# A change to a kernel

A Trainium2 kernel in raw Bass. Each change is traced through the code before it is run; then its result is given, and at the end why.

## The inputs

From the reference program:

~~~python
D_MODEL = 1024
BATCH = 1
SEQ = 512
DEPTH = 1
DEC_BATCH = 8
DEC_SEQ = 1
PAST_LEN = 4096
PAGE_SIZE = 128
N_META = 16
POOL_WIDTH = D_MODEL // 2
POOL_WINDOWS = (2, 4, 8, 16)
N_POOL_GROUPS = len(POOL_WINDOWS)
POOL_GROUP = POOL_WIDTH // N_POOL_GROUPS
POOL_STATE = max(POOL_WINDOWS) - 1
HEAD_DIM = 64
N_HEADS = (D_MODEL // 2) // HEAD_DIM
N_KV_HEADS = 2
GQA_GROUP = N_HEADS // N_KV_HEADS
ATTN_WIDTH = N_HEADS * HEAD_DIM
KV_WIDTH = N_KV_HEADS * HEAD_DIM
MIX_WIDTH = POOL_WIDTH + ATTN_WIDTH
IN_WIDTH = POOL_WIDTH + ATTN_WIDTH + 2 * KV_WIDTH
WINDOW = 128
BLOCK = 128
ROPE_DIM = HEAD_DIM // 4
ROPE_THETA = 500000.0
D_FF = ((8 * D_MODEL // 3 + 127) // 128) * 128
EPS = 1e-6
SCALE = HEAD_DIM ** -0.5
NEG_INF = -1e30
kernel_name = 'hymba_pool_swa_sink_macaron_step'
_drawn_inputs = setup_inputs
def setup_inputs(seed: int = 0) -> dict:
    key = jax.random.key(seed)
    ks = jax.random.split(key, 24)
    nrm = lambda k, shape, scale: scale * jax.random.normal(k, shape, jnp.float32)
    gain = lambda k, shape: 1.0 + 0.05 * jax.random.normal(k, shape, jnp.float32)
    n_win = min(WINDOW, PAST_LEN)
    return {
        'x_prompt': nrm(ks[0], (BATCH, SEQ, D_MODEL), 1.0),
        'x_sample': nrm(ks[1], (DEC_BATCH, DEC_SEQ, D_MODEL), 1.0),
        'state_pool': nrm(ks[2], (DEPTH, DEC_BATCH, POOL_STATE, POOL_WIDTH), 1.0),
        'cache_k': nrm(ks[3], (DEPTH, DEC_BATCH, n_win, N_KV_HEADS, HEAD_DIM), 1.0),
        'cache_v': nrm(ks[4], (DEPTH, DEC_BATCH, n_win, N_KV_HEADS, HEAD_DIM), 1.0),
        'meta_tokens': nrm(ks[5], (N_META, D_MODEL), 1.0),
        'ffn1_norm': gain(ks[6], (DEPTH, D_MODEL)),
        'ffn1_w_gate': nrm(ks[7], (DEPTH, D_MODEL, D_FF), D_MODEL ** -0.5),
        'ffn1_w_up': nrm(ks[8], (DEPTH, D_MODEL, D_FF), D_MODEL ** -0.5),
        'ffn1_w_down': nrm(ks[9], (DEPTH, D_FF, D_MODEL), D_FF ** -0.5),
        'mix_norm': gain(ks[10], (DEPTH, D_MODEL)),
        'w_in': nrm(ks[11], (DEPTH, D_MODEL, IN_WIDTH), D_MODEL ** -0.5),
        'q_norm': gain(ks[12], (DEPTH, HEAD_DIM)),
        'k_norm': gain(ks[13], (DEPTH, HEAD_DIM)),
        'attn_sinks': nrm(ks[14], (DEPTH, N_HEADS), 1.0),
        'pool_w': nrm(ks[15], (DEPTH, N_POOL_GROUPS, POOL_GROUP, POOL_GROUP), POOL_GROUP ** -0.5),
        'pool_scale': gain(ks[16], (DEPTH, POOL_WIDTH)),
        'w_out': nrm(ks[17], (DEPTH, MIX_WIDTH, D_MODEL), MIX_WIDTH ** -0.5),
        'ffn2_norm': gain(ks[18], (DEPTH, D_MODEL)),
        'ffn2_w_gate': nrm(ks[19], (DEPTH, D_MODEL, D_FF), D_MODEL ** -0.5),
        'ffn2_w_up': nrm(ks[20], (DEPTH, D_MODEL, D_FF), D_MODEL ** -0.5),
        'ffn2_w_down': nrm(ks[21], (DEPTH, D_FF, D_MODEL), D_FF ** -0.5),
    }
def setup_inputs(seed=0):
    import zlib
    import numpy as np
    out = dict(_drawn_inputs(seed))
    spreads = {}
    factors = {'q_norm': 8.0, 'attn_sinks': 8.0, 'ffn2_norm': 3.401}
    for name, (base, spread) in spreads.items():
        noise = np.random.default_rng([zlib.crc32(name.encode()), seed]).standard_normal(out[name].shape)
        drawn = base * np.exp(spread * noise) if base else spread * noise
        out[name] = __import__('jax').numpy.asarray(drawn.astype(out[name].dtype))
    for name, factor in factors.items():
        out[name] = (out[name] * factor).astype(out[name].dtype)
    return out
~~~

## The kernel

This version passes the check below. Parts that the changes do not touch are left out, as marked.

~~~python
import math
from contextlib import ExitStack
import numpy as np
import concourse.bass as bass
from concourse import mybir
ALU = mybir.AluOpType
ACT = mybir.ActivationFunctionType
F32 = mybir.dt.float32
F32R = mybir.dt.float32r
BF16 = mybir.dt.bfloat16
AX = mybir.AxisListType.X
P = 128
D = 1024
KD = D // P
F = 2816
KF = F // P
META, SEQ, NDEC = 16, 512, 8
TP = META + SEQ
NT = TP + NDEC
NH_ALL = NT // 2
NOUT = SEQ + NDEC
NH_OUT = NOUT // 2
HD = 64
HEADS, KVH = 8, 2
GQ = HEADS // KVH
WIN = 128
POOLW = 512
NG = 4
WINDOWS = (2, 4, 8, 16)
STATE = 15
BLKS = 6
PAD = (-META) % P
NBLK = (PAD + TP) // P
QT = SEQ // P
PAST = 4096
ROPE = HD // 4
# ... lines 37 to 40 left out
N_GAIN = G_K + 1
C_SINK = N_GAIN
C_DSINK = C_SINK + HEADS
C_IDENT = C_DSINK + 1
N_FIXED = C_IDENT + P
RAW = 3
PLAIN = (4, 1)
PARTS = ((4, 7, 7), (7, 7, 7))
TILES = (8, 7, 7)
AT = (0, 8, 15)
KC = KD // 2
BLK = KC * P
IN_UNITS, OUT_UNITS = 10, KD
U_A1 = 0
U_B1 = U_A1 + 2 * PLAIN[0]
U_IN = U_B1 + 3 * KD
U_OUT = U_IN + IN_UNITS
U_A2 = U_OUT + OUT_UNITS
U_B2 = U_A2 + 2 * PLAIN[1]
U_END = U_B2 + 3 * KD
PROD = {"P1": (0, 0), "P7": (1, 5), "P6": (2, 6), "P2": (3, 2), "P5": (4, 4), "P3": (5, 3), "P4": (6, 1)}
# ... lines 62 to 70 stand in the diff
    for b in (U_B1, U_B2):
        if b <= u < b + 3 * KD:
# ... lines 73 to 76 left out
def product_no(s, p, i, name):
    n, at = PARTS[s][p], 7 * unit_no(s, p)
# ... lines 79 to 88 left out
def build(nc, a):
    ctx = ExitStack()
    at = [0]
    base = (nc.sbuf_base + 31) // 32 * 32
    ARENA = (nc.sbuf_usable_end - base) // 32 * 32 - 32
    ctx.enter_context(nc.sbuf_tensor("arena", [P, ARENA // 4], F32))
    def place(name, shape, dt=F32, offset=None):
        size = int(np.prod(shape[1:])) * (2 if dt == BF16 else 4)
        size = (size + 31) // 32 * 32
        o = at[0] if offset is None else offset
        if offset is None:
            at[0] += size
            assert at[0] <= ARENA, (name, at[0])
        return nc.alloc_sbuf_tensor_at(name, list(shape), dt, offset=base + o), o + size
    xT, _ = place("xT", [P, KD, NT])
    xhi_at = at[0]
    xhi7, _ = place("xhi7", [P, KC, 7 * NH_ALL], F32R)
    xlo_at = at[0]
    xlo7, _ = place("xlo7", [P, KC, 7 * NH_ALL], F32R)
    xfull, _ = place("xfull", [P, KC, 7 * NH_ALL], offset=xlo_at)
    xhi, xhi_end = place("xhi", [P, KD, NT], F32R, offset=xhi_at)
    xlo, xlo_end = place("xlo", [P, KD, NT], F32R, offset=xlo_at)
    h_at = at[0]
    hhi, _ = place("hhi", [P, TILES[0], NT], F32R)
    hlo, _ = place("hlo", [P, TILES[0], NT], F32R)
# ... lines 114 to 117 left out
    wlo7, _ = place("wlo7", [P, 3, 7, BLK], F32R, offset=w_at)
    whi7_at = at[0]
    whi7, _ = place("whi7", [P, 2, 7, BLK], F32R)
# ... lines 121 to 123 left out
    wlo, o = place("wlo", [P, 2, KD, P], F32R, offset=o)
    assert o <= whi7_at
    rstd, _ = place("rstd", [P, NT])
# ... lines 127 to 137 stand in the diff
    ones, _ = place("ones", [P, 1])
    headsel, _ = place("headsel", [P, 2])
    nrm, _ = place("nrm", [P, 2, 2 * BLKS])
    qnrm, _ = place("qnrm", [P, 2, GQ * QT * KVH])
    dnrm, _ = place("dnrm", [HD, 2])
    eps64, _ = place("eps64", [P, 1])
    identb, _ = place("identb", [P, P], BF16)
    maskb, _ = place("maskb", [P, 2, 2 * P], BF16)
    eps, _ = place("eps", [P, 1])
    warm, _ = place("warm", [P, 1])
    dsum, _ = place("dsum", [P, NDEC])
    small, _ = place("small", [P, 2, 32])
    nsink, _ = place("nsink", [P, HEADS + 1])
    ngain, _ = place("ngain", [P, 3 * KD])
    gains, sink, ident = fixed[:, 0:N_GAIN], fixed[:, C_SINK:C_DSINK], fixed[:, C_IDENT:N_FIXED]
# ... lines 153 to 157 left out
    mhi, o = place("mhi", [P, KD, NOUT], F32R, offset=o)
    mlo, o = place("mlo", [P, KD, NOUT], F32R, offset=o)
    assert o <= h_end
# ... lines 161 to 167 stand in the diff
    sinT, o = place("sinT", [P, NT], offset=o)
    dq, o = place("dq", [P, NDEC, KVH, GQ], offset=o)
    assert o <= h_at
    o = whi7_at
    ckT, o = place("ckT", [P, NDEC, P], offset=o)
    cv, o = place("cv", [P, NDEC, P], offset=o)
    stT, o = place("stT", [P, NG, NDEC, STATE + 1], offset=o)
    kT, o = place("kT", [P, PAD + NT], offset=o)
# ... lines 176 to 178 left out
    up, o = place("up", [P, 2, 16 + NT], offset=o)
    wsum, o = place("wsum", [P, 2, 16 + NT], offset=o)
    dprobT, o = place("dprobT", [P, HD], offset=o)
    dprob, o = place("dprob", [HD, P], offset=o)
    assert o <= w_end, (o, w_end)
# ... lines 184 to 195 stand in the diff
    ps = ctx.enter_context(nc.psum_tensor("ps", [P, 8, 512], F32))
# ... lines 197 to 204 stand in the diff
        return ps[:, xbank(s, p, i), 0:n]
    def pair_bank(s, p, i, n):
        return ps[:, xbank(s, p, i) + 1, 0:n]
    def single_bank(n):
        return ps[:, 4, 0:n]
    def sem(name):
        return ctx.enter_context(nc.semaphore(name))
# ... lines 212 to 217 left out
    unit_done = sem("unit_done")
    evacuated = sem("evacuated")
# ... lines 220 to 232 left out
    nsum_filled = sem("nsum_filled")
    root_ready = sem("root_ready")
    inv_ready = sem("inv_ready")
# ... lines 236 to 240 left out
    zg_ready = sem("zg_ready")
    partner_there = [sem("partner_there0"), sem("partner_there1")]
    zsq_read = sem("zsq_read")
    cos_ready = sem("cos_ready")
    sin_ready = sem("sin_ready")
    rot_ready = sem("rot_ready")
# ... lines 247 to 250 left out
    dq_ready = sem("dq_ready")
    dscores_filled = sem("dscores_filled")
# ... lines 253 to 258 stand in the diff
    pooled = sem("pooled")
    phi_ready = sem("phi_ready")
    plo_ready = sem("plo_ready")
    step = sem("step")
    newk_placed = sem("newk_placed")
# ... lines 264 to 266 left out
    prob_ready = sem("prob_ready")
    probs_turned = sem("probs_turned")
    probT_ready = sem("probT_ready")
    attended = sem("attended")
    ohi_ready = sem("ohi_ready")
    olo_ready = sem("olo_ready")
    dnmax_ready = sem("dnmax_ready")
    dexp_ready = sem("dexp_ready")
    dprob_ready = sem("dprob_ready")
    dohi_ready = sem("dohi_ready")
    dolo_ready = sem("dolo_ready")
# ... lines 278 to 311 left out
    E_MIX = E_B1 + 3 * KD
# ... lines 313 to 317 left out
    E_USE = {u: E_MIX + i for i, u in enumerate(PAIR_USES)}
    before = {}
    for i, u in enumerate(PAIR_USES):
        prev = [v for v in PAIR_USES[:i] if pair_of[v] == pair_of[u]]
        before[u] = E_USE[prev[-1]] + 1 if prev else E_MIX - 1 + pair_of[u]
    filled = {u: i + 1 for i, u in enumerate(extra)}
# ... lines 324 to 332 left out
    def x_pair(t, d, n):
        return t[:, d // 2, (d % 2) * 2 * n:(d % 2 + 1) * 2 * n]
# ... lines 335 to 351 stand in the diff
    @block.sync
    def _(sp):
        def load(c, src, at):
# ... lines 355 to 403 left out
        for dst, src in ((cosT[:], a["cos"]), (sinT[:], a["sin"]), (ckT[:], a["ck"]), (cv[:], a["cv"]),
                         (stT[:], a["state"]), (poolw[:], a["pool_w"])):
# ... lines 406 to 410 left out
        last = slice(PAD + TP - WIN, PAD + TP)
# ... lines 412 to 423 left out
        sp.wait_ge(pooled, NG)
        sp.dma_start(a["o_pp"], ulast[:]).then_inc(mix_sent, 16)
        sp.dma_start(a["o_ps"], stT[:]).then_inc(mix_sent, 16)
        for d in range(3, KD):
            load(U_OUT + d, a["w_out"], d * KD * P)
            if d == 4:
                sp.wait_ge(mix_sent, 16 * 6)
                sp.wait_ge(unit_done, U_OUT + 2)
# ... lines 432 to 436 left out
        for p in (1, 2):
            later_units(1, p, U_B2 + p * KD - 1)
# ... lines 439 to 445 stand in the diff
                kk = at(k) if at else k
                if wait_k:
                    wait_k(k)
                for w, lo in ((whi, 0), (whi, 1), (wlo, 0)):
# ... lines 450 to 457 stand in the diff
        def x_split(n):
            return lambda k, lo, h: x_pair(xlo7 if lo else xhi7, k, n)[:, h * n:(h + 1) * n]
        def columns(hi, lo_t, c0, n):
            return lambda k, lo, h: (lo_t if lo else hi)[:, k, c0 + h * n:c0 + (h + 1) * n]
# ... lines 462 to 466 left out
        def early(c, dst, pairs, n, wait, first=False, last=False):
# ... lines 468 to 488 left out
        def norm_spread(i, c0, n, inv):
            pe.wait_ge(inv_ready, inv)
            for b, (h, o) in enumerate(blocks(c0, n)):
                last = nc.tensor.transpose(nsum[:, h, o:o + P], nrm[:, 1, b:b + 1].to_broadcast([P, P]), ident[:, :])
            last.then_inc(spread, 1)
        def plain_products_1():
# ... lines 495 to 522 left out
            for f in (2, 3):
                for j in range(2):
                    pe.wait_ge(evacuated, E_A1 + 2 * f + j - (3 if f == 2 else 1))
                    plain(2 * f + j, pair[j])
        def plain_products_2():
# ... lines 528 to 530 left out
            def plain(j, ks=None, wait_k=None):
                if ks is None or ks[0] == 0:
                    pe.wait_ge(evacuated, E_A2 + j - 1)
                product(U_A2 + j, pair[j], KD, x_split(n), n, wait_k, ks, chunk)
# ... lines 535 to 541 stand in the diff
            n = STAGES[s]["n"]
            block, slot = PROD[name]
            dst = (chain_bank(s, p, i, n) if name in ("P1", "P6", "P5", "P3") else
                   pair_bank(s, p, i, n) if name in ("P7", "P4") else single_bank(n))
            first = name in ("P1", "P7", "P2")
            for pr in range(KC):
                cols = slice(pr * P, (pr + 1) * P)
# ... lines 549 to 604 left out
        def down(s, p, d, ks=None):
# ... lines 606 to 643 left out
        def project(m, ks=None, wait_k=None):
            name = MIX[m]
            if ks is None or ks[0] == 0:
                pe.wait_ge(evacuated, before[name])
            q = name[0] == "q"
            n = NH_OUT if q else NH_ALL
            product(U_IN + m, pair[pair_of[name]], KD, columns(xhi, xlo, META if q else 0, n), n, wait_k, ks)
        def k_sums():
            pe.wait_ge(zg_ready, 1)
# ... lines 653 to 657 left out
            last.then_inc(nsum_filled, 1)
        def k_spread():
            pe.wait_ge(inv_ready, 3)
            for b, (h, o) in enumerate(blocks(0, NH_ALL)):
                src = knrm[:, b, :]
                last = nc.tensor.transpose(nsum[:, h, o:o + P], src, ident[:, :])
            last.then_inc(spread, 1)
# ... lines 665 to 683 stand in the diff
        project(0, None, x_there)
        norm_sums(1, 0, NH_ALL)
        project(1, [0])
# ... lines 687 to 694 left out
        pe.wait_ge(evacuated, E_USE["v"] + 1)
        pe.wait_ge(pads_zero, 2)
        for b in range(NBLK):
            nc.tensor.transpose(flat[:, b * P:(b + 1) * P], vT[:, b * P:(b + 1) * P], ident[:, :])
# ... lines 699 to 713 stand in the diff
        def pool_map(g):
            dst = use(f"P{g}")
            pe.wait_ge(pooled, g + 1)
            for s in range(2):
                last = nc.tensor.matmul(dst[:, s, 0:NH_OUT], poolw[:, g, :], gate[:, s * NH_OUT:(s + 1) * NH_OUT],
# ... lines 719 to 736 stand in the diff
                                 maskb[:, min(t, 1):min(t, 1) + 1, :].to_broadcast([P, 2, 2 * P]), start=True,
                                 stop=False, skip_group_check=True)
            for k in (0, 2, 1, 3):
                g, j = head_of(i, k)
                rows = slice(g * HD, (g + 1) * HD)
# ... lines 742 to 745 left out
        def turn_probs(i):
            pe.wait_ge(prob_ready, i + 1)
            for b in range(2):
                for j in range(GQ):
                    last = nc.tensor.transpose(banks_of[i % 3][:, b, j * P:(j + 1) * P], prob[:, i % 2, j, b * P:(b + 1) * P],
# ... lines 751 to 757 stand in the diff
                    last = nc.tensor.matmul(banks_of[i % 3][g * HD:(g + 1) * HD, 0, 0:2 * P],
                                            tok[:, (t + b) * P + g * HD:(t + b) * P + (g + 1) * HD],
# ... lines 760 to 842 stand in the diff
        for p in range(3):
            part(1, p)
    @block.scalar
    def _(act):
# ... lines 847 to 849 left out
        def split_hi(c):
# ... lines 851 to 854 left out
            nc.scalar.copy(whi[:, c % 2, 0:t, :], raw[:, c % RAW, 0:t, :]).then_inc(whi_ready, 1)
# ... lines 856 to 1041 left out
        def split_next(m):
            split_hi(U_IN + m + 2)
        def spread_z(x):
            c0, n = (0, NH_ALL) if x == 0 else (META, NH_OUT)
            act.wait_ge(evacuated, E_USE[MIX[x + (x > 0)]] + 1)
# ... lines 1047 to 1056 stand in the diff
            if x:
                sq_x = nc.scalar.activation(dzsq[:, :, x - 1], gate[:, TP:NT], ACT.Square)
            sq_x.then_inc(zg_ready, 1)
            act.wait_ge(zg_ready, x + 1)
            act.wait_ge(pads_zero, 5)
            half = ROPE // 2
            for h in range(0, P, HD):
                for to, src in ((h, h + half), (h + half, h)):
                    act.dma_start(partner[to:to + half, x % 2, c0:c0 + 2 * n],
                                  zg[src:src + half, x % 2, c0:c0 + 2 * n]).then_inc(partner_there[x % 2], 16)
        def exps(i):
            act.wait_ge(nmax_ready, i + 1)
            if i >= 2:
                act.wait_ge(probs_turned, i - 1)
            s = i % 2
            for j in range(GQ):
                nc.scalar.activation(prob[:, s, j, :], banks_of[i % 3][:, j // 2, (j % 2) * 2 * P:(j % 2 + 1) * 2 * P],
                                     ACT.Exp, scale=qscale(i, j), bias=small[:, s, 4 + j:5 + j],
                                     accum_out=small[:, s, 12 + j:13 + j])
            nc.scalar.activation(small[:, s, 16:20], small[:, s, 8:12], ACT.Exp).then_inc(exp_ready, 1)
        def out_probT(i):
# ... lines 1078 to 1088 stand in the diff
        def pool_hi(g):
            act.wait_ge(evacuated, E_USE[f"P{g}"] + 1)
            nc.scalar.copy(mhi[:, g, :], pooled_out[:, :]).then_inc(phi_ready, 1)
        split_next(0)
        spread_z(0)
        split_next(1)
        root(nrm[:, 0, :], nsum[:, 0, 0:2 * BLKS], HD, 3).then_inc(root_ready, 1)
        split_next(2)
# ... lines 1097 to 1138 stand in the diff
            x_hi(x_pair(xhi7, d, NH_OUT), d, 2, META, NH_OUT)
            square(2, d, META, NH_OUT)
# ... lines 1141 to 1159 left out
    def _(dve):
# ... lines 1161 to 1295 left out
        def invert(i, dst, src):
            dve.wait_ge(root_ready, i)
            nc.vector.reciprocal(dst, src).then_inc(inv_ready, 1)
# ... lines 1299 to 1431 left out
        def split_next(m):
            split_lo(U_IN + m + 2)
# ... lines 1434 to 1441 left out
        def rotate(x):
            c0, n = (0, NH_ALL) if x == 0 else (META, NH_OUT)
            cols = slice(c0, c0 + 2 * n)
            if x:
                dve.wait_ge(rot_ready, x)
            dve.wait_ge(partner_there[x % 2], 16 * 2 * KVH * (x // 2 + 1))
            nc.vector.tensor_tensor(sq[:, cols], partner[:, x % 2, cols], sinT[:, cols], ALU.mult
                                    ).then_inc(sin_ready, 1)
            if x == 0:
                dve.wait_ge(rot_ready, 1)
                dve.wait_ge(spread, 3)
                nc.vector.tensor_tensor(halves(kT[:, PAD:PAD + NT], n), halves(hid[:, cols], n), nsum[:, :, 0:n],
                                        ALU.mult).then_inc(qk_ready, 1)
# ... lines 1455 to 1469 left out
        def pool_out(g):
            dve.wait_ge(pair_filled, filled[f"P{g}"])
            if g:
                dve.wait_ge(plo_ready, g)
            nc.vector.tensor_scalar(halves(pooled_out[:, :], NH_OUT), pair[0][:, :, 0:NH_OUT],
                                    gains[:, G_POOL + g:G_POOL + g + 1], None, ALU.mult).then_inc(evacuated, 1)
        def take_u(g):
            if g >= 2:
                dve.wait_ge(pair_filled, filled[f"P{g - 2}"])
                dve.wait_ge(summed, summed_at[g - 2])
            scaled(6 + g, up[:, g % 2, 16:16 + NT], 0, NH_ALL)
        def maxima(i):
            s = i % 2
            dve.wait_ge(scored, KVH * (i + 1))
            sc = banks_of[i % 3].rearrange("p s (j k) -> p (s j) k", k=2 * P)
            chain(nc.vector.tensor_reduce(small[:, s, 0:4], sc, AX, ALU.max))
            chain(nc.vector.tensor_tensor(two_by_two(small[:, s, 28:32]), two_by_two(small[:, s, 0:4]), qscale(i),
                                          ALU.mult))
            chain(nc.vector.scalar_tensor_tensor(out=two_by_two(small[:, s, 4:8]), in0=two_by_two(small[:, s, 28:32]),
                                                 scalar=-1.0, in1=step_sinks(nsink[:, 0:HEADS], i), op0=ALU.mult,
                                                 op1=ALU.min))
            nc.vector.tensor_tensor(two_by_two(small[:, s, 8:12]), two_by_two(small[:, s, 4:8]), step_sinks(sink, i),
                                    ALU.add).then_inc(nmax_ready, 1)
        def normalise(i):
            s = i % 2
            dve.wait_ge(exp_ready, i + 1)
            chain(nc.vector.tensor_tensor(small[:, s, 20:24], small[:, s, 12:16], small[:, s, 16:20], ALU.add))
            chain(nc.vector.reciprocal(small[:, s, 24:28], small[:, s, 20:24]))
            for j in range(GQ):
                last = nc.vector.tensor_scalar(prob[:, s, j, :], prob[:, s, j, :], small[:, s, 24 + j:25 + j], None,
# ... lines 1500 to 1506 stand in the diff
                                    mhi[:, c:c + 2, t * P:(t + 1) * P].bitcast(F32), ALU.subtract
                                    ).then_inc(olo_ready, 1)
# ... lines 1509 to 1512 left out
        dve.wait_ge(root_ready, 3)
        chain(nc.vector.reciprocal(nrm[:, 1, :], nrm[:, 0, :]))
        nc.vector.tensor_copy(knrm[:, :, :].rearrange("p b (g e) -> p (b g) e", g=KVH),
                              nrm[:, 1, :].rearrange("p (c o) -> p c o", o=1).to_broadcast([P, KVH * BLKS, HD])
                              ).then_inc(inv_ready, 1)
# ... lines 1518 to 1524 left out
        nc.vector.tensor_copy(tok[:, vals], tokps[:, vals]).then_inc(tok_ready, 1)
        nc.vector.tensor_copy(tok[0:NDEC, new], tokps[0:NDEC, new]).then_inc(tok_ready, 1)
# ... lines 1527 to 1609 stand in the diff
            nc.vector.tensor_tensor(x_d, outpair[d % 2][:, :, 0:NH_OUT], x_d, ALU.add).then_inc(evacuated, 1)
            split_lo(U_OUT + d + 2)
# ... lines 1612 to 1618 left out
            if d % 2:
                t_lo(1, d // 2, NH_OUT)
# ... lines 1621 to 1627 stand in the diff
        plain_hid(1, 0, pair[1])
        hid_lo(1, 0, 0)
# ... lines 1630 to 1632 left out
    def _(pool):
        pool.wait_ge(unit_done, U_IN)
        nc.gpsimd.memset(kT[:, 0:PAD], 0.0).then_inc(pads_zero, 1)
        nc.gpsimd.memset(vT[:, 0:PAD], 0.0).then_inc(pads_zero, 1)
        nc.gpsimd.memset(up[:, :, 0:16], 0.0).then_inc(pads_zero, 1)
# ... lines 1638 to 1654 stand in the diff
                src = dst
        pool.wait_ge(pads_zero, 4)
        pool.wait_ge(mixin_loaded, 16 * 6)
        for x in range(5):
            cols = slice(0 if x == 0 else META, NT)
            pool.wait_ge(zg_ready, x + 1)
            if x == 1:
# ... lines 1662 to 1669 stand in the diff
            nc.gpsimd.tensor_tensor(dst, hid[:, cols], sq[:, cols], ALU.add).then_inc(rot_ready, 1)
            pool.wait_ge(rot_ready, x + 1)
        pool.wait_ge(pads_zero, 6)
        for g in range(KVH):
            rows = slice(g * HD, (g + 1) * HD)
            nc.gpsimd.tensor_copy(dq[rows, :, g, :], qT[rows, :, SEQ:NOUT].rearrange("p j b -> p b j")
                                  ).then_inc(dq_ready, 1)
            pool.wait_ge(dq_ready, g + 1)
        def pool_lo(g):
# ... lines 1679 to 1696 stand in the diff
    eye = np.eye(P, dtype=np.float32)
    half = ROPE // 2
# ... lines 1699 to 1716 left out
    src = lambda name, *shape: _np.asarray(inputs[name]).reshape(shape)
# ... lines 1718 to 1743 left out
        both = [units(src(f"ffn{i}_w_{w}", D, F), KD, 1) for w in ("gate", "up")]
        both = _np.concatenate(both, 2).reshape(P, KF, 2, KC, 2, P)
# ... lines 1746 to 1764 left out
~~~

## The check

Each version is built for the chip and then run in the instruction-level simulator with its race detector on. The run must end, and the outputs must be finite and agree with the reference within bounds. A version can fail by a data race, a semaphore race, a deadlock, NaN or inf, wrong values, a read of memory that it has not written, or a refusal by the build. The simulator fills memory that was never written with NaN and refuses most reads of bytes that still belong to an earlier tile.

## Change 1, to the kernel above

~~~diff
--- before.py
+++ after.py
@@ -62,9 +62,9 @@
 FIRST_STEP = ("P1", "P7", "P6", "P2", "P5")
 LATER_STEP = ("P1", "P7", "P3", "P6", "P4", "P2", "P5")
 MIX = ["k", "v", "q0", "q1", "q2", "q3", "u0", "u1", "u2", "u3"]
-PAIR_USES = ["k", "v", "q0", "q1", "q2", "q3", "u0", "u1", "P0", "u2", "P1", "u3", "P2", "so", "P3"]
-PAIR1 = {"v", "q1", "q3", "u1"}
-NORM_AT = (1, 2, 5)
+PAIR_USES = ["k", "v", "q0", "q1", "q2", "q3", "u0", "u1", "P0", "u2", "P1", "u3", "P2", "P3"]
+PAIR1 = {"v", "q1", "q3"}
+NORM_AT = (1, 2, 6)
 SQSUM_AT = (0, KD - 1, 2 * (KD - 1))
 WARM = 7
 def tiles_of(u):
@@ -127,11 +127,14 @@
     gate, _ = place("gate", [P, NT])
     act_gate, _ = place("act_gate", [P, NT])
     hid, _ = place("hid", [P, NT])
+    upn_at = at[0]
     upn, _ = place("upn", [P, NT])
     p1c, _ = place("p1c", [P, NH_ALL])
     u2c, _ = place("u2c", [P, 2, NH_ALL])
     u4c, _ = place("u4c", [P, NH_ALL])
-    t4, _ = place("t4", [P, KC, NH_ALL])
+    t4, t4_end = place("t4", [P, KC, NH_ALL])
+    prob, prob_end = place("prob", [P, 2, GQ, 2 * P], offset=upn_at)
+    assert prob_end <= t4_end
     sq, _ = place("sq", [P, NT])
     sqsum, _ = place("sqsum", [P, NT])
     fixed, _ = place("fixed", [P, N_FIXED])
@@ -161,7 +164,6 @@
     zg, o = place("zg", [P, 2, NT], offset=xhi_end)
     zsq, o = place("zsq", [P, 2, NT], offset=o)
     partner, o = place("partner", [P, 2, NT], offset=o)
-    prob, _ = place("prob", [P, 2, GQ, 2 * P], offset=xhi_end)
     assert o <= xlo_at
     qT, o = place("qT", [P, GQ, NOUT], offset=xlo_end)
     cosT, o = place("cosT", [P, NT], offset=o)
@@ -184,12 +186,12 @@
     o = w_at
     tok, o = place("tok", [P, (NBLK + 1) * P], offset=o)
     knrm, _ = place("knrm", [P, BLKS, P], offset=o)
-    dscore, _ = place("dscore", [HD, P], offset=o)
     probT, o = place("probT", [P, 2, GQ * P], offset=o)
     dscoreT, o = place("dscoreT", [P, HD], offset=o)
     dout, o = place("dout", [P, NDEC, GQ], offset=o)
     dsmall, o = place("dsmall", [HD, 8], offset=o)
     dzsq, o = place("dzsq", [P, NDEC, GQ], offset=o)
+    dscore, o = place("dscore", [HD, P], offset=o)
     assert o <= raw_at
     ybuf, _ = place("ybuf", [P, 2, NOUT], offset=xhi_at)
     pooled_out = act_gate[:, 0:NOUT]
@@ -197,8 +199,8 @@
     pair = [ps[:, 0:2, :], ps[:, 2:4, :]]
     nsum = ps[:, 4:6, :]
     turn = ps[:, 6:8, :]
-    banks_of = [ps[:, 2:4, :], ps[:, 4:6, :], ps[:, 6:8, :]]
-    outpair = [ps[:, 0:2, :], ps[:, 6:8, :]]
+    banks_of = [nsum, turn, pair[1]]
+    outpair = pair
     def xbank(s, p, i):
         return 0 if (PARTS[s][p] - 1 - i) % 2 else 6
     def chain_bank(s, p, i, n):
@@ -253,6 +255,8 @@
     dscores_kept = sem("dscores_kept")
     dprobs_filled = sem("dprobs_filled")
     dprobs_kept = sem("dprobs_kept")
+    douts_filled = sem("douts_filled")
+    douts_kept = sem("douts_kept")
     warmed = sem("warmed")
     pair_filled = sem("pair_filled")
     summed = sem("summed")
@@ -335,17 +339,18 @@
     def tokens(t, pr, slot, n, slots=1):
         return t[:, pr, slot * n:(slot + slots) * n]
     def head_of(i, k):
-        return k // 2, 2 * (i % 2) + k % 2
+        return k // 2, 2 * (i // QT) + k % 2
     def two_by_two(v):
         return v.rearrange("p (g j) -> p g j", g=KVH)
     def step_sinks(v, i):
-        return two_by_two(v)[:, :, 2 * (i % 2):2 * (i % 2) + 2]
+        return two_by_two(v)[:, :, 2 * (i // QT):2 * (i // QT) + 2]
     def qscale(i, k=None):
         if k is not None:
             g, j = head_of(i, k)
-            c = (j * QT + i // 2) * KVH + g
+            c = (j * QT + i % QT) * KVH + g
             return qnrm[:, 1, c:c + 1]
-        return qnrm[:, 1, :].rearrange("p (j t g) -> p g j t", j=GQ, t=QT)[:, :, 2 * (i % 2):2 * (i % 2) + 2, i // 2]
+        return qnrm[:, 1, :].rearrange("p (j t g) -> p g j t", j=GQ, t=QT)[
+            :, :, 2 * (i // QT):2 * (i // QT) + 2, i % QT]
     def squares(d):
         return (sq, hid)[d % 2] if d else sqsum
     block = ctx.enter_context(nc.Block())
@@ -439,7 +444,8 @@
             downs(1, p)
     @block.tensor
     def _(pe):
-        def product(c, dst, tiles, x, n, wait_k=None, ks=None, at=None):
+        def product(c, dst, tiles, x, n, wait_k=None, ks=None, at=None, end=None):
+            end = tiles - 1 if end is None else end
             if ks is None or ks[0] == 0:
                 pe.wait_ge(wlo_ready, c + 1)
             for k in ks or range(tiles):
@@ -450,8 +456,8 @@
                     for h in range(2):
                         last = nc.tensor.matmul(dst[:, h, 0:n], w[:, c % 2, kk, :], x(k, lo, h),
                                                 start=(k == 0 and w is whi and not lo),
-                                                stop=(k == tiles - 1 and w is wlo))
-            if not ks or ks[-1] == tiles - 1:
+                                                stop=(k == end and w is wlo))
+            if not ks or ks[-1] == end:
                 last.then_inc(unit_done, 1)
         def chunk(k):
             return (k % 2) * KC + k // 2
@@ -535,7 +541,7 @@
             plain(0, None, x_there)
             norm_sums(2, META, n)
             plain(1, [0, 1])
-            norm_spread(2, META, n, 5)
+            norm_spread(2, META, n, 6)
             plain(1, [2, 3, 4, 5, 6, 7])
             pe.wait_ge(rstd_ready, 3)
         def unit_product(s, p, i, name):
@@ -665,19 +671,19 @@
         def q_sums(j):
             if j == 0:
                 pe.wait_ge(tok_ready, 2)
+            elif j == 2:
+                pe.wait_ge(probT_ready, 1)
             pe.wait_ge(zg_ready, j + 2)
             for t in range(QT):
                 c = (j * QT + t) * KVH
-                last = nc.tensor.matmul(nsum[:, 0, c:c + KVH], zsq[:, (j + 1) % 2, META + t * P:META + (t + 1) * P],
+                last = nc.tensor.matmul(nsum[:, j // 2, c:c + KVH], zsq[:, (j + 1) % 2, META + t * P:META + (t + 1) * P],
                                  headsel[:, :], start=True, stop=True)
             if j == GQ - 1:
                 for g in range(KVH):
                     rows = slice(g * HD, (g + 1) * HD)
                     last = nc.tensor.matmul(nsum[g * NDEC * GQ:(g + 1) * NDEC * GQ, 1, 0:1], dzsq[rows, :, :],
                                             headsel[rows, g:g + 1], start=True, stop=True)
-                last.then_inc(nsum_filled, 1)
-            else:
-                last.then_inc(zsq_read, 1)
+            last.then_inc(nsum_filled if j % 2 else zsq_read, 1)
         def x_there(k):
             pe.wait_ge(xlo_ready, KD + k + 1)
         half = [[0, 1, 2, 3], [4, 5, 6, 7]]
@@ -699,15 +705,12 @@
         nc.tensor.transpose(flat[0:NDEC, NBLK * P:(NBLK + 1) * P], vT[:, PAD + TP:PAD + NT], ident[:, :]
                             ).then_inc(tok_filled, 1)
         project(3, half[1])
-        project(4, half[0])
+        project(4, [0, 1])
         q_sums(0)
-        project(4, half[1])
+        project(4, [2, 3, 4])
+        q_sums(1)
+        project(4, [5, 6, 7])
         project(5, half[0])
-        q_sums(1)
-        project(5, half[1])
-        project(6, half[0])
-        q_sums(2)
-        project(6, half[1])
         def use(name):
             pe.wait_ge(evacuated, before[name])
             return pair[pair_of[name]]
@@ -719,18 +722,24 @@
                                         start=True, stop=True)
             last.then_inc(pair_filled, 1)
         def scores(i):
-            t = i // 2
-            if i < 2:
+            t = i % QT
+            if i == 0:
                 pe.wait_ge(masks_made, 1)
-                pe.wait_ge(rot_ready, 5)
+                pe.wait_ge(rot_ready, 3)
                 pe.wait_ge(root_ready, 4)
-                pe.wait_ge(evacuated, E_USE["u1"] + 1)
             elif i == 2:
-                pe.wait_ge(dscores_kept, 2)
-            else:
+                pe.wait_ge(evacuated, E_USE["q3"] + 1)
+            elif i > 2:
                 pe.wait_ge(olo_ready, i - 2)
             if i == 3:
+                pe.wait_ge(root_ready, 5)
+            elif i == 4:
+                pe.wait_ge(rot_ready, 5)
+                pe.wait_ge(dscores_kept, 2)
+            elif i == 6:
                 pe.wait_ge(dprobs_kept, 1)
+            elif i == 7:
+                pe.wait_ge(douts_kept, 1)
             dst = [banks_of[i % 3][:, j // 2, (j % 2) * 2 * P:(j % 2 + 1) * 2 * P] for j in range(GQ)]
             for g in range(KVH):
                 nc.tensor.matmul(banks_of[i % 3][:, g, :], identb[:, :],
@@ -751,7 +760,7 @@
                                                ident[:, :])
             last.then_inc(probs_turned, 1)
         def attend(i):
-            t = i // 2
+            t = i % QT
             pe.wait_ge(probT_ready, i + 1)
             for b in range(2):
                 for g in range(KVH):
@@ -760,83 +769,92 @@
                                             probT[:, b, g * 2 * P:(g + 1) * 2 * P], start=(b == 0), stop=(b == 1))
                     if b:
                         last.then_inc(attended, 1)
-        def decode_scores(bs):
-            if bs[0] == 0:
-                pe.wait_ge(newk_placed, 1)
-                pe.wait_ge(dq_ready, KVH)
-            for b in bs:
-                last = nc.tensor.matmul(turn[:, 0, b * HEADS:(b + 1) * HEADS], ckT[:, b, :], dq[:, b, :, :],
+        def decode_scores():
+            pe.wait_ge(newk_placed, 1)
+            pe.wait_ge(dq_ready, KVH)
+            pe.wait_ge(probT_ready, 2)
+            for b in range(NDEC):
+                last = nc.tensor.matmul(turn[:, 1, b * HEADS:(b + 1) * HEADS], ckT[:, b, :], dq[:, b, :, :],
                                         start=True, stop=True)
-            if bs[-1] == NDEC - 1:
-                last.then_inc(dscores_filled, 1)
+            last.then_inc(dscores_filled, 1)
         def decode_turn():
             pe.wait_ge(dscores_kept, 1)
-            nc.tensor.transpose(turn[0:HD, 0, 0:P], dscoreT[:, :], ident[:, :]).then_inc(dscores_filled, 1)
+            nc.tensor.transpose(turn[0:HD, 1, 0:P], dscoreT[:, :], ident[:, :]).then_inc(dscores_filled, 1)
         def decode_turn_back():
             pe.wait_ge(dprob_ready, 1)
-            pe.wait_ge(probT_ready, 1)
-            nc.tensor.transpose(banks_of[0][:, 1, 0:HD], dprob[:, :], ident[0:HD, 0:HD]).then_inc(dprobs_filled, 1)
+            pe.wait_ge(probT_ready, 4)
+            nc.tensor.transpose(nsum[:, 1, 0:HD], dprob[:, :], ident[0:HD, 0:HD]).then_inc(dprobs_filled, 1)
         def decode_attend():
-            dst = use("so")
             pe.wait_ge(newv_placed, 16 * NDEC)
+            pe.wait_ge(dprobs_kept, 1)
+            pe.wait_ge(probT_ready, 5)
             by_row = dprobT[:, :].rearrange("p (g b j) -> p g b j", g=KVH, b=NDEC)
             for b in range(NDEC):
-                last = nc.tensor.matmul(dst[:, 0, b * HEADS:(b + 1) * HEADS], cv[:, b, :], by_row[:, :, b, :],
+                last = nc.tensor.matmul(turn[:, 1, b * HEADS:(b + 1) * HEADS], cv[:, b, :], by_row[:, :, b, :],
                                         start=True, stop=True)
-            last.then_inc(pair_filled, 1)
-        project(7, half[0])
-        q_sums(3)
-        project(7, half[1])
-        pool_map(0)
-        scores(0)
-        scores(1)
-        for k in range(4):
-            project(8, [k])
-            decode_scores([2 * k, 2 * k + 1])
-        project(8, [4, 5])
-        decode_turn()
-        project(8, [6, 7])
+            last.then_inc(douts_filled, 1)
         def out_product(d, ks=None):
             if ks is None or ks[0] == 0:
                 if d == 0:
                     pe.wait_ge(evacuated, E_OUT)
                 elif d == 1:
-                    pe.wait_ge(olo_ready, 2 * QT - 2)
+                    pe.wait_ge(olo_ready, 6)
                 else:
                     pe.wait_ge(evacuated, E_OUT + d - 1)
-            def pooled_there(k):
-                if d == 1 and k < NG - 1:
-                    pe.wait_ge(plo_ready, k + 1)
-            product(U_OUT + d, outpair[d % 2], KD, columns(mhi, mlo, 0, NH_OUT), NH_OUT, pooled_there, ks)
-        for i in range(2 * QT):
-            turn_probs(i)
-            if i + 2 < 2 * QT:
-                scores(i + 2)
-            elif i == 6:
-                out_product(1, [0, 1, 2])
-            else:
-                pool_map(3)
-            attend(i)
-            if i == 0:
-                decode_turn_back()
-                pool_map(1)
-            elif i == 1:
-                project(9, [0, 1, 2])
-            elif i == 2:
-                project(9, [3, 4])
-            elif i == 3:
-                project(9, [5, 6, 7])
-            elif i == 4:
-                pool_map(2)
-            elif i == 5:
-                decode_attend()
-            elif i == 7:
-                out_product(0, [0, 1, 2])
-        pe.wait_ge(plo_ready, NG)
-        pe.wait_ge(dolo_ready, 1)
-        pe.wait_ge(olo_ready, 2 * QT)
-        out_product(0, [3, 4, 5, 6, 7])
-        out_product(1, [3, 4, 5, 6, 7])
+            def mixed_there(k):
+                if d < 2:
+                    pe.wait_ge(*((plo_ready, k + 1) if k < NG else (dolo_ready, 1) if k < NG + 2 else
+                                 (olo_ready, 2 * QT)))
+            product(U_OUT + d, outpair[d % 2], KD, columns(mhi, mlo, 0, NH_OUT), NH_OUT, mixed_there, ks,
+                    end=NG - 1 if d < 2 else None)
+        scores(0)
+        scores(1)
+        project(5, half[1])
+        project(6, half[0])
+        turn_probs(0)
+        scores(2)
+        attend(0)
+        q_sums(2)
+        q_sums(3)
+        project(6, half[1])
+        turn_probs(1)
+        scores(3)
+        attend(1)
+        decode_scores()
+        project(7, [0, 1, 2, 3, 4])
+        decode_turn()
+        project(7, [5, 6, 7])
+        turn_probs(2)
+        scores(4)
+        pool_map(0)
+        attend(2)
+        project(8, half[0])
+        turn_probs(3)
+        scores(5)
+        attend(3)
+        decode_turn_back()
+        project(8, half[1])
+        turn_probs(4)
+        scores(6)
+        pool_map(1)
+        attend(4)
+        decode_attend()
+        project(9, half[0])
+        turn_probs(5)
+        scores(7)
+        attend(5)
+        project(9, half[1])
+        turn_probs(6)
+        pool_map(2)
+        attend(6)
+        turn_probs(7)
+        out_product(1, [0, 1, 4, 5])
+        attend(7)
+        pool_map(3)
+        out_product(1, [2, 6, 7])
+        out_product(0, [0, 1, 4, 5, 2, 6, 7])
+        out_product(0, [3])
+        out_product(1, [3])
         for d in range(2, KD):
             out_product(d)
         plain_products_2()
@@ -1047,10 +1065,10 @@
             if x >= 2:
                 act.wait_ge(sin_ready, x - 1)
                 act.wait_ge(cos_ready, x - 1)
-                if x == 2:
-                    act.wait_ge(nsum_filled, 3)
+                if x == 3:
+                    act.wait_ge(zsq_read, 1)
                 else:
-                    act.wait_ge(zsq_read, x - 2)
+                    act.wait_ge(nsum_filled, 3 + (x == 4))
             nc.scalar.activation(zg[:, x % 2, c0:c0 + 2 * n], gate[:, c0:c0 + 2 * n], ACT.Copy,
                                  scale=gains[:, G_Q + (x == 0):G_Q + (x == 0) + 1])
             sq_x = nc.scalar.activation(zsq[:, x % 2, c0:c0 + 2 * n], gate[:, c0:c0 + 2 * n], ACT.Square)
@@ -1078,11 +1096,9 @@
             act.wait_ge(probs_turned, i + 1)
             if i >= 1:
                 act.wait_ge(attended, KVH * i)
-            else:
-                act.wait_ge(dexp_ready, 1)
             nc.scalar.copy(probT[:, :, :], banks_of[i % 3][:, :, :]).then_inc(probT_ready, 1)
         def out_hi(i):
-            t, c = i // 2, NG + 2 * (i % 2)
+            t, c = i % QT, NG + 2 * (i // QT)
             act.wait_ge(attended, KVH * (i + 1))
             nc.scalar.copy(mhi[:, c:c + 2, t * P:(t + 1) * P],
                            banks_of[i % 3][:, 0, 0:2 * P].rearrange("p (j q) -> p j q", j=2)).then_inc(ohi_ready, 1)
@@ -1097,42 +1113,57 @@
         spread_z(1)
         split_next(3)
         spread_z(2)
+        def q_root(r):
+            cols = slice(r * QT * KVH * 2, (r + 1) * QT * KVH * 2)
+            act.wait_ge(nsum_filled, 4 + r)
+            return nc.scalar.activation(qnrm[:, 0, cols], nsum[:, r, cols], ACT.Sqrt, scale=1.0, bias=eps64[:, 0:1])
+        q_root(0).then_inc(root_ready, 1)
         split_next(4)
         spread_z(3)
-        split_next(5)
+        exps(0)
         spread_z(4)
-        split_next(6)
-        act.wait_ge(nsum_filled, 4)
-        nc.scalar.activation(qnrm[:, 0, :], nsum[:, 0, 0:GQ * QT * KVH], ACT.Sqrt, scale=1.0, bias=eps64[:, 0:1])
+        out_probT(0)
+        exps(1)
+        out_hi(0)
+        q_root(1)
         nc.scalar.activation(dnrm[:, 0:1], nsum[0:HD, 1, 0:1], ACT.Sqrt, scale=1.0, bias=eps64[0:HD, 0:1]
                              ).then_inc(root_ready, 1)
-        split_next(7)
-        exps(0)
-        exps(1)
+        split_next(5)
+        out_probT(1)
+        exps(2)
+        out_hi(1)
+        split_next(6)
+        exps(3)
+        out_probT(2)
         act.wait_ge(dnmax_ready, 1)
         nc.scalar.activation(dprob[:, :], dscore[:, :], ACT.Exp, scale=dnrm[:, 1:2], bias=dsmall[:, 1:2],
                              accum_out=dsmall[:, 3:4])
         nc.scalar.activation(dsmall[:, 4:5], dsmall[:, 2:3], ACT.Exp).then_inc(dexp_ready, 1)
+        out_hi(2)
+        split_next(7)
+        exps(4)
+        out_probT(3)
         pool_hi(0)
-        for i in range(2 * QT):
-            out_probT(i)
-            if i == 2:
-                split_next(8)
-            elif i == 5:
-                split_next(9)
-            out_hi(i)
-            if i + 2 < 2 * QT:
-                exps(i + 2)
-            if i == 0:
-                pool_hi(1)
-            elif i == 4:
-                pool_hi(2)
-            if i == 6:
-                act.wait_ge(evacuated, E_USE["so"] + 1)
-                nc.scalar.copy(mhi[:, NG:NG + GQ, SEQ:NOUT], dout[:, :, :].rearrange("p b j -> p j b")
-                               ).then_inc(dohi_ready, 1)
-            elif i == 7:
-                pool_hi(3)
+        out_hi(3)
+        exps(5)
+        out_probT(4)
+        split_next(8)
+        out_hi(4)
+        pool_hi(1)
+        exps(6)
+        out_probT(5)
+        act.wait_ge(douts_kept, 1)
+        nc.scalar.copy(mhi[:, NG:NG + GQ, SEQ:NOUT], dout[:, :, :].rearrange("p b j -> p j b")
+                       ).then_inc(dohi_ready, 1)
+        out_hi(5)
+        exps(7)
+        split_next(9)
+        out_probT(6)
+        pool_hi(2)
+        out_hi(6)
+        out_probT(7)
+        out_hi(7)
+        pool_hi(3)
         for d in range(KD):
             split_hi(U_OUT + d + 2)
             act.wait_ge(evacuated, E_OUT + d + 1)
@@ -1500,7 +1531,7 @@
                                                ALU.mult)
             last.then_inc(prob_ready, 1)
         def out_lo(i):
-            t, c = i // 2, NG + 2 * (i % 2)
+            t, c = i % QT, NG + 2 * (i // QT)
             dve.wait_ge(ohi_ready, i + 1)
             nc.vector.tensor_tensor(mlo[:, c:c + 2, t * P:(t + 1) * P],
                                     banks_of[i % 3][:, 0, 0:2 * P].rearrange("p (j q) -> p j q", j=2),
@@ -1527,83 +1558,91 @@
         take_z(2)
         split_next(3)
         rotate(1)
+        nc.vector.tensor_copy(ckT[:, :, WIN - 1], kT[:, PAD + TP:PAD + NT]).then_inc(newk_placed, 1)
+        rotate(2)
+        dve.wait_ge(root_ready, 4)
+        half_q = QT * KVH * 2
+        nc.vector.reciprocal(qnrm[:, 1, 0:half_q], qnrm[:, 0, 0:half_q]).then_inc(inv_ready, 1)
         take_z(3)
         split_next(4)
-        rotate(2)
+        dve.wait_ge(inv_ready, 4)
+        maxima(0)
+        rotate(3)
+        maxima(1)
         take_z(4)
-        split_next(5)
-        rotate(3)
+        normalise(0)
+        rotate(4)
+        maxima(2)
+        normalise(1)
+        out_lo(0)
         dve.wait_ge(pads_zero, 3)
         take_u(0)
-        split_next(6)
-        nc.vector.tensor_copy(ckT[:, :, WIN - 1], kT[:, PAD + TP:PAD + NT]).then_inc(newk_placed, 1)
-        dve.wait_ge(zg_ready, 5)
-        pool_mean(0)
-        rotate(4)
-        dve.wait_ge(root_ready, 4)
-        nc.vector.reciprocal(qnrm[:, 1, :], qnrm[:, 0, :])
+        dve.wait_ge(root_ready, 5)
+        nc.vector.reciprocal(qnrm[:, 1, half_q:2 * half_q], qnrm[:, 0, half_q:2 * half_q])
         nc.vector.reciprocal(dnrm[:, 1:2], dnrm[:, 0:1]).then_inc(inv_ready, 1)
-        dve.wait_ge(inv_ready, 4)
-        take_u(1)
-        split_next(7)
-        pool_out(0)
-        maxima(0)
-        maxima(1)
-        normalise(0)
+        split_next(5)
+        maxima(3)
         dve.wait_ge(dscores_filled, 1)
         for g in range(KVH):
             last = nc.vector.tensor_copy(
                 dscoreT[:, g * NDEC * GQ:(g + 1) * NDEC * GQ].rearrange("p (b j) -> p b j", b=NDEC),
-                turn[:, 0, 0:HD].rearrange("p (b h) -> p b h", b=NDEC)[:, :, g * GQ:(g + 1) * GQ])
+                turn[:, 1, 0:HD].rearrange("p (b h) -> p b h", b=NDEC)[:, :, g * GQ:(g + 1) * GQ])
         last.then_inc(dscores_kept, 1)
+        dve.wait_ge(zg_ready, 5)
+        pool_mean(0)
+        normalise(2)
+        out_lo(1)
+        split_next(6)
         dve.wait_ge(dscores_filled, 2)
-        nc.vector.tensor_copy(dscore[:, :], turn[0:HD, 0, 0:P]).then_inc(dscores_kept, 1)
+        nc.vector.tensor_copy(dscore[:, :], turn[0:HD, 1, 0:P]).then_inc(dscores_kept, 1)
         dve.wait_ge(dscores_kept, 2)
+        dve.wait_ge(inv_ready, 5)
         chain(nc.vector.tensor_reduce(dsmall[:, 0:1], dscore[:, :], AX, ALU.max))
         chain(nc.vector.tensor_tensor(dsmall[:, 7:8], dsmall[:, 0:1], dnrm[:, 1:2], ALU.mult))
         chain(nc.vector.scalar_tensor_tensor(out=dsmall[:, 1:2], in0=dsmall[:, 7:8], scalar=-1.0,
                                              in1=ndsink, op0=ALU.mult, op1=ALU.min))
         nc.vector.tensor_tensor(dsmall[:, 2:3], dsmall[:, 1:2], dsink, ALU.add).then_inc(dnmax_ready, 1)
-        pool_mean(1)
+        take_u(1)
+        normalise(3)
+        pool_out(0)
+        maxima(4)
+        out_lo(2)
         dve.wait_ge(dexp_ready, 1)
         chain(nc.vector.tensor_tensor(dsmall[:, 5:6], dsmall[:, 3:4], dsmall[:, 4:5], ALU.add))
         chain(nc.vector.reciprocal(dsmall[:, 6:7], dsmall[:, 5:6]))
         nc.vector.tensor_scalar(dprob[:, :], dprob[:, :], dsmall[:, 6:7], None, ALU.mult).then_inc(dprob_ready, 1)
+        pool_mean(1)
+        split_next(7)
+        normalise(4)
+        maxima(5)
+        out_lo(3)
+        dve.wait_ge(dprobs_filled, 1)
+        nc.vector.tensor_copy(dprobT[:, :], nsum[:, 1, 0:HD]).then_inc(dprobs_kept, 1)
         take_u(2)
-        for i in range(2 * QT):
-            if i == 6:
-                pool_mean(3)
-            elif i == 7:
-                pool_out(3)
-            if i + 1 < 2 * QT:
-                normalise(i + 1)
-            if i == 5:
-                maxima(7)
-                split_next(9)
-                out_lo(i)
-                dve.wait_ge(pair_filled, filled["so"])
-                for g in range(KVH):
-                    rows = slice(g * HD, (g + 1) * HD)
-                    last = nc.vector.tensor_copy(dout[rows, :, :],
-                                                 pair[0][rows, 0, 0:HD].rearrange("p (b h) -> p b h", b=NDEC)[
-                                                     :, :, g * GQ:(g + 1) * GQ])
-                last.then_inc(evacuated, 1)
-            if i + 2 < 2 * QT and i != 5:
-                maxima(i + 2)
-            if i == 0:
-                dve.wait_ge(dprobs_filled, 1)
-                nc.vector.tensor_copy(dprobT[:, :], banks_of[0][:, 1, 0:HD]).then_inc(dprobs_kept, 1)
-            if i != 5:
-                out_lo(i)
-            if i == 0:
-                pool_out(1)
-                pool_mean(2)
-            elif i == 2:
-                split_next(8)
-            elif i == 3:
-                take_u(3)
-            elif i == 4:
-                pool_out(2)
+        normalise(5)
+        pool_out(1)
+        maxima(6)
+        split_next(8)
+        out_lo(4)
+        dve.wait_ge(douts_filled, 1)
+        for g in range(KVH):
+            rows = slice(g * HD, (g + 1) * HD)
+            last = nc.vector.tensor_copy(dout[rows, :, :],
+                                         turn[rows, 1, 0:HD].rearrange("p (b h) -> p b h", b=NDEC)[
+                                             :, :, g * GQ:(g + 1) * GQ])
+        last.then_inc(douts_kept, 1)
+        pool_mean(2)
+        normalise(6)
+        maxima(7)
+        out_lo(5)
+        take_u(3)
+        split_next(9)
+        normalise(7)
+        pool_out(2)
+        out_lo(6)
+        out_lo(7)
+        pool_mean(3)
+        pool_out(3)
         for d in range(KD):
             dve.wait_ge(unit_done, U_OUT + d + 1)
             x_d = halves(xT[:, d, META:NT], NH_OUT)
@@ -1621,7 +1660,7 @@
             if d == 4:
                 weight_sums(1, 0, 0)
                 weight_lo(1, 0, 0, 0)
-        invert(5, nrm[:, 1, 0:BLKS], nrm[:, 0, 0:BLKS])
+        invert(6, nrm[:, 1, 0:BLKS], nrm[:, 0, 0:BLKS])
         weight_lo(1, 0, 0, 2)
         dve.wait_ge(rstd_ready, 3)
         plain_gate(1, 0, pair[0])
@@ -1638,17 +1677,13 @@
         nc.gpsimd.memset(wsum[:, :, 0:16], 0.0).then_inc(pads_zero, 1)
         nc.gpsimd.memset(partner[:, :, :], 0.0).then_inc(pads_zero, 1)
         nc.gpsimd.memset(dq[:, :, :, :], 0.0).then_inc(pads_zero, 1)
-        after_probs = {(2, 0): 2, (3, 0): 6, (3, 2): 7}
-        def window_sums(g, first=0, last=None):
-            if first == 0:
-                pool.wait_ge(evacuated, E_USE[f"u{g}"] + 1)
-                if g:
-                    pool.wait_ge(pooled, g)
-            src = wsum[:, (2 * g - first + 1) % 2, :] if first else up[:, g % 2, :]
-            for s in range(first, g + 1 if last is None else last):
+        def window_sums(g):
+            pool.wait_ge(evacuated, E_USE[f"u{g}"] + 1)
+            if g:
+                pool.wait_ge(pooled, g)
+            src = up[:, g % 2, :]
+            for s in range(g + 1):
                 dst = wsum[:, (2 * g - s) % 2, :]
-                if (g, s) in after_probs:
-                    pool.wait_ge(prob_ready, after_probs[g, s])
                 nc.gpsimd.tensor_tensor(dst[:, 16:16 + TP], src[:, 16:16 + TP],
                                         src[:, 16 - (1 << s):16 + TP - (1 << s)], ALU.add).then_inc(summed, 1)
                 pool.wait_ge(summed, summed_at[g] - g + s)
@@ -1662,8 +1697,6 @@
                 pool.wait_ge(qk_ready, 1)
             nc.gpsimd.tensor_tensor(hid[:, cols], zg[:, x % 2, cols], cosT[:, cols], ALU.mult
                                     ).then_inc(cos_ready, 1)
-            if x == 4:
-                window_sums(0)
             pool.wait_ge(cos_ready, x + 1)
             pool.wait_ge(sin_ready, x + 1)
             dst = hid[:, :] if x == 0 else qT[:, x - 1, :]
@@ -1679,18 +1712,16 @@
             pool.wait_ge(phi_ready, g + 1)
             nc.gpsimd.tensor_tensor(mlo[:, g, :], pooled_out[:, :], mhi[:, g, :].bitcast(F32), ALU.subtract
                                     ).then_inc(plo_ready, 1)
+        window_sums(0)
         window_sums(1)
-        pool.wait_ge(dprob_ready, 1)
         pool_lo(0)
         window_sums(2)
-        pool.wait_ge(prob_ready, 3)
         pool_lo(1)
-        window_sums(3, 0, 2)
-        pool_lo(2)
-        window_sums(3, 2)
         pool.wait_ge(dohi_ready, 1)
         nc.gpsimd.tensor_tensor(mlo[:, NG:NG + GQ, SEQ:NOUT], dout[:, :, :].rearrange("p b j -> p j b"),
                                 mhi[:, NG:NG + GQ, SEQ:NOUT].bitcast(F32), ALU.subtract).then_inc(dolo_ready, 1)
+        window_sums(3)
+        pool_lo(2)
         pool_lo(3)
     ctx.close()
 def constants():
~~~

### Trace

1. The hunks, in order.
- Constants: `PAIR_USES` loses "so", `PAIR1` loses "u1", and `NORM_AT` becomes (1, 2, 6).
- `prob` moves to `upn_at`. `dscore` now advances `o`, so it no longer lies over `probT`.
- `banks_of` becomes nsum (banks 4, 5), turn (6, 7), pair[1] (2, 3). `outpair` becomes `pair`.
- `douts_filled` and `douts_kept` are new.
- Step i becomes token tile `i % QT` with head half `i // QT`.
- `product` gains `end`.
- `q_sums` splits over nsum banks 4 and 5. Decode moves to bank 7 and nsum bank 5.
- PE, ACT, DVE and Pool are reordered. The ckT copy moves to just after `rotate(1)`. `after_probs` goes.

2. Space. `prob` takes 2·4·256·4 = 8192 B. Its region is upn 2144, p1c 1088, u2c 2144, u4c 1088 and t4 4288, or 10752 B. The assert holds. The dscore group comes to 3072+3072+4096+256+128+32+128+512 = 11296 B from `w_at`. `raw_at` is left out, so that assert stays unjudged; growth is 512 B.

3. Is evacuation order still `PAIR_USES`? DVE issues take_z(3), take_z(4), take_u(0), take_u(1), pool_out(0), take_u(2), pool_out(1), take_u(3), pool_out(2), pool_out(3). That is q2, q3, u0, u1, P0, u2, P1, u3, P2, P3, and PE fills them in the same order. All u and P now use pair[0], and `before` names the preceding use.

4. Norm counters. q_sums(1) raises `nsum_filled` to 4 and q_sums(3) raises it to 5; j = 0 and 2 raise `zsq_read`. `root_ready` reaches 4 at `q_root(0)` and 5 at the dnrm activation. `inv_ready` reaches 4 and 5. The third norm is therefore 6, as in `NORM_AT`, `invert(6` and `norm_spread(2, META, n, 6)`. For zsq reuse, x=3 waits `zsq_read` 1 (q_sums(0), slot 1) and x=4 waits `nsum_filled` 4 (q_sums(1), slot 0). Both match their readers.

5. Columns of qnrm. For j in 0..1, c = (j·4+t)·2+g runs 0..15; for j in 2..3 it runs 16..31. `half_q` = 16. Steps 0..3 read only the first half, after `dve.wait_ge(inv_ready, 4)`. `maxima(4)` follows `dve.wait_ge(inv_ready, 5)`. ACT's scale operand is covered through `nmax_ready`.

6. Score banks.
- scores(0) writes 4, 5 after `root_ready` 4, when q_root(0) has read bank 4.
- scores(1) writes 6, 7.
- scores(2) writes 2, 3 after q3's evacuation.
- q_sums(2) writes bank 5 after `probT_ready` 1; attend(0) holds bank 4 only.
- scores(3) waits `olo_ready` 1 and `root_ready` 5, so both nsum banks are read.

The last trip, scores(7), takes turn after `olo_ready` 5 and `douts_kept` 1.

7. Decode banks. decode_scores writes bank 7 after `probT_ready` 2, while attend(1) uses bank 6. scores(4) waits `dscores_kept` 2. decode_turn_back writes bank 5 after `probT_ready` 4, and scores(6) waits `dprobs_kept`. decode_attend writes bank 7 after `probT_ready` 5. No two engines meet in one bank on these paths.

8. Slots of `small` and `prob`. maxima(2) follows normalise(0), maxima(3) follows normalise(1), and so on to maxima(7) after normalise(6). exps(i) waits `probs_turned` i−1. probT is single, and out_probT(i) waits `attended` 2i. The old dexp wait guarded the dscore overlay, which is gone.

9. Deadlock, first trips. PE scores(0) needs `rot_ready` 3, which needs DVE rotate(2) and ACT spread_z(2); both precede anything that depends on scores. DVE take_z(4) needs project(5), issued after scores(1), and only maxima(0), rotate(3) and maxima(1) stand before it. ACT spread_z(4) follows exps(0), which needs maxima(0). PE then turns step 0 after normalise(0), and that needs only exps(0). No cycle.

10. Middle. PE attend(2) stands behind pool_map(0), which needs take_u(1) and pool_mean(0). pool_mean(0) needs window_sums(0), and Pool waits there only for u0. DVE reaches both before out_lo(2). pool_out(1) needs `plo_ready` 1, hence pool_hi(0), which stands before exps(5) on ACT. gate reuse: each pool_mean(g+1) follows pool_out(g).

11. End. pool_map(2) needs `pooled` 3, from pool_mean(2) before normalise(6). pool_out(2) needs `plo_ready` 2, reached after window_sums(2). pool_map(3) needs pool_mean(3), which comes after out_lo(7); attend(7) precedes pool_map(3) on PE. pool_lo(2) needs pool_hi(2), which follows out_probT(6). Everything advances.

12. Output products. For d=1 the ks are [0,1,4,5], [2,6,7], [3]; start falls at k=0 and stop at k=3. k=4,5 read steps 0..3, covered by `olo_ready` 6, plus decode columns by `dolo_ready` 1. k=6,7 wait `olo_ready` 8. `ks[-1] == end` holds only for the [3] calls, issued for d=0 then d=1, so `unit_done` stays ordered. pair[1] was last used by step 5, and `olo_ready` 6 covers it. In plain_products_2, j=0 waits for d=6 and j=1 for d=7, the last users of those pairs.

13. The moved copy `nc.vector.tensor_copy(ckT[:, :, WIN - 1], kT[:, PAD + TP:PAD + NT])`. kT comes from DVE in rotate(0), with `qk_ready`. Formerly rotate(2) had waited `rot_ready` 2 first, and Pool reaches 2 only after `qk_ready` 1. Now only rotate(1)'s `rot_ready` 1 and `partner_there[1]` are printed before the copy. The VectorE page of the Trainium skill says the drain does not make a same-engine read-after-write safe, but that one intervening DVE op or a semaphore removes the stale read. The tok copies and rotate(1)'s own multiply intervene. A semaphore path may also run through `tok_filled`, if `flat` lies in nsum and PE waits for rotate(0)'s read, or through q0's evacuation. Those lines are left out, so a strict race there stays possible but unproven.

14. Weighing. Counters, banks, slots and queue orders all close on printed lines. The riskiest new access is the early read of kT for ckT. Intervening DVE instructions cover it on the chip, but no printed semaphore does. A data race there is the main alternative, with the unseen `raw_at` assert behind it. The forecast is a pass, held with moderate confidence.

Verdict before the run: it passes the check (chance of passing: 66 in 100).

### Result

The version passed the check. It also gave the right result on a Trainium2 chip.

## Why change 1 passed

A near version failed with a data race:

~~~text
PsumBankConflict: PSUM bank conflict (core 0): DVE READ(ps) and the earlier Activation READ(ps) both use PSUM bank 2, partitions 0-31, and nothing orders them: the earlier instruction is Activation instruction #289 and engine DVE is only synchronized with Activation instructions through #283.
Prior Instruction I-8891 : ACT Activation out=[dt.float32@prob_72_set+256:[[2048, 128], [1, 256]], dt.float32@small_87_set+13:[[64, 128], [1, 1]]] in=[dt.float32@ps_set+1280:[[4096, 128], [1, 256]], dt.float32@small_87_set+5:[[64, 128], [1, 1]], dt.float32@qnrm_79_set+40:[[64, 128], [1, 1]], 0] func=ActivationFunctionType.Exp 
[cut]
~~~

From that version to this one:

~~~diff
--- before.py
+++ after.py
@@ -200,5 +200,5 @@
     nsum = ps[:, 4:6, :]
     turn = ps[:, 6:8, :]
-    banks_of = [ps[:, 2:4, :], ps[:, 4:6, :], ps[:, 6:8, :]]
+    banks_of = [nsum, turn, pair[1]]
     outpair = pair
     def xbank(s, p, i):
@@ -711,4 +711,5 @@
         q_sums(1)
         project(4, [5, 6, 7])
+        project(5, half[0])
         def use(name):
             pe.wait_ge(evacuated, before[name])
@@ -807,7 +808,7 @@
             product(U_OUT + d, outpair[d % 2], KD, columns(mhi, mlo, 0, NH_OUT), NH_OUT, mixed_there, ks,
                     end=NG - 1 if d < 2 else None)
-        project(5)
         scores(0)
         scores(1)
+        project(5, half[1])
         project(6, half[0])
         turn_probs(0)
~~~

The riskiest place is `pair[1]`, which serves both projection q3 and a step's scores. PE runs `project(5, ...)` into banks 2 and 3, and DVE evacuates them in `take_z(4)`, which it issues only after `maxima(0)`, `rotate(3)` and `maxima(1)`. With `banks_of = [nsum, turn, pair[1]]`, steps 0 and 1 score in banks 4 to 7. Step 2 is the first in `pair[1]`, and `scores(2)` holds at `pe.wait_ge(evacuated, E_USE["q3"] + 1)`.

In the near version step 0 owned banks 2 and 3, while `scores(0)` waited only on `masks_made`, `rot_ready` and `root_ready`. The message's Activation is an Exp with `small` offset 5, `prob` offset 256, `ps` offset 1280 (bank 2, column 256) and `qnrm` offset 40 (32 + 8). That is `exps(0)`, j = 1. The DVE read is `take_z(4)` by elimination. DVE's reads of bank 2 up to `maxima(0)` come before `exps(0)` through `nmax_ready`, and those from `normalise(0)` on come after it through `exp_ready`. By the code, `scores(0)` also overwrites q3 before its evacuation, because DVE issues `take_z(4)` after `maxima(0)`, which waits for step 0's scores; no run shows that separately.

The deciding rule, from the message and the PSUM page, is that two engines may not access one bank and quadrant unordered, reads against reads included.

The trace in hindsight. The forecast was right. Step 6 decided it: "scores(2) writes 2, 3 after q3's evacuation".

Step 2's total of 11296 B is false. `knrm, _ = place(...)` does not advance `o`, so `knrm` lies under `probT` and its 3072 B do not count; the group ends at 8224 B from `w_at`. The growth of 512 B is right.

Step 9 has two false statements. "needs project(5), issued after scores(1)": `project(5, half[0])` is issued before `scores(0)`; only `half[1]` follows `scores(1)`. "that needs only exps(0)": `normalise(0)` also stands behind `take_z(4)`, hence behind `project(5, half[1])`. PE issues that before `turn_probs(0)`, so no cycle follows.

Step 13's doubt rested on left-out lines. The checker reported no race there, and the chip run was right, though one right run does not prove the order. The `raw_at` assert doubt of step 2 is settled, since the kernel built.

To carry over. When attention steps are rotated over PSUM banks that projections also use, check for the first step in each shared bank that its score matmul waits for the projection's evacuation, and where the evacuating engine issues that read among the steps' own reads.
